# A change to a kernel

A Trainium2 kernel in raw Bass. Each change is traced through the code before it is run; then its result is given, and at the end why.

## The inputs

From the reference program:

~~~python
D_MODEL = 1024
BATCH = 1
SEQ = 512
DEPTH = 1
DEC_BATCH = 1
DEC_SEQ = 1024
PAST_LEN = 128
GRID_W = 64
HEAD_DIM = 64
N_Q_HEADS = 8
N_KV_HEADS = 2
Q_PER_KV = N_Q_HEADS // N_KV_HEADS
ATTN_WIDTH = N_Q_HEADS * HEAD_DIM
KV_WIDTH = N_KV_HEADS * HEAD_DIM
POOL_WINDOWS = (2, 4, 8, 16)
N_POOL_GROUPS = len(POOL_WINDOWS)
POOL_WIDTH = D_MODEL - ATTN_WIDTH
POOL_GROUP_DIM = POOL_WIDTH // N_POOL_GROUPS
MIX_WIDTH = ATTN_WIDTH + POOL_WIDTH
IN_WIDTH = ATTN_WIDTH + 2 * KV_WIDTH + POOL_WIDTH
D_FF = 4 * D_MODEL
Q_BLOCK = 128
ROPE_THETA = 10000.0
EPS = 1e-6
kernel_name = "hymba_attn_pool_encoder"
_drawn_inputs = setup_inputs
def setup_inputs(seed: int = 0) -> dict:
    key = jax.random.key(seed)
    ks = jax.random.split(key, 13)
    f32 = jnp.float32
    def nrm(k, shape, scale):
        return jax.random.normal(k, shape, f32) * scale
    return {
        "x_prompt": nrm(ks[0], (BATCH, SEQ, D_MODEL), 1.0),
        "x_sample": nrm(ks[1], (DEC_BATCH, DEC_SEQ, D_MODEL), 1.0),
        "norm1_g": 1.0 + nrm(ks[2], (DEPTH, D_MODEL), 0.05),
        "w_in": nrm(ks[3], (DEPTH, D_MODEL, IN_WIDTH), D_MODEL ** -0.5),
        "q_norm_g": 1.0 + nrm(ks[4], (DEPTH, HEAD_DIM), 0.05),
        "k_norm_g": 1.0 + nrm(ks[5], (DEPTH, HEAD_DIM), 0.05),
        "w_pool": nrm(ks[6], (DEPTH, N_POOL_GROUPS, POOL_GROUP_DIM, POOL_GROUP_DIM), POOL_GROUP_DIM ** -0.5),
        "pool_scale": 1.0 + nrm(ks[7], (DEPTH, POOL_WIDTH), 0.1),
        "w_out": nrm(ks[8], (DEPTH, MIX_WIDTH, D_MODEL), MIX_WIDTH ** -0.5),
        "norm2_g": 1.0 + nrm(ks[9], (DEPTH, D_MODEL), 0.05),
        "w_up": nrm(ks[10], (DEPTH, D_MODEL, D_FF), D_MODEL ** -0.5),
        "w_down": nrm(ks[11], (DEPTH, D_FF, D_MODEL), D_FF ** -0.5),
    }
def setup_inputs(seed=0):
    import zlib
    import numpy as np
    out = dict(_drawn_inputs(seed))
    spreads = {}
    factors = {'q_norm_g': 8.0, 'k_norm_g': 8.0}
    for name, (base, spread) in spreads.items():
        noise = np.random.default_rng([zlib.crc32(name.encode()), seed]).standard_normal(out[name].shape)
        drawn = base * np.exp(spread * noise) if base else spread * noise
        out[name] = __import__('jax').numpy.asarray(drawn.astype(out[name].dtype))
    for name, factor in factors.items():
        out[name] = (out[name] * factor).astype(out[name].dtype)
    return out
~~~

## The kernel

This version passes the check below. Parts that the changes do not touch are left out, as marked.

~~~python
from contextlib import ExitStack
import numpy as np
import concourse.bass as bass
from concourse import mybir
ALU = mybir.AluOpType
ACT = mybir.ActivationFunctionType
AX = mybir.AxisListType
F32 = mybir.dt.float32
F32R = mybir.dt.float32r
P = 128
D = 1024
KT = D // P
# ... lines 13 to 20 left out
INW = QKVW + GROUPS * P
SEQ_P, SEQ_S = 512, 1024
T = SEQ_P + SEQ_S
# ... lines 24 to 32 stand in the diff
SCALE = HEAD ** -0.5
THETA = 10000.0
GRID_W = 64
# ... lines 36 to 38 left out
def hybrid_layer(nc, x, g1, w_in, gqk, w_pool, pool_scale, w_out, g2, w_up, w_down,
                 ident_d, rope_d, edge_d, y):
    with ExitStack() as ctx:
        def sem(name):
            return ctx.enter_context(nc.semaphore(name))
        def at(name, off, shape, dt=F32):
            return nc.alloc_sbuf_tensor_at(name, [P] + shape, dt, offset=BASE + off)
# ... lines 46 to 62 left out
        X = M
        concat = at("concat", X, [KT, T])
        h2hi = at("h2hi", X, [KT, T], F32R)
# ... lines 66 to 73 left out
        R = X + 24576 + 4 * GROUPS * UPW
# ... lines 75 to 77 left out
        S = R + 43008
# ... lines 79 to 83 left out
        xin = at("xin", W, [2, D])
        xs = at("xs", W + 8192, [D])
# ... lines 86 to 88 left out
        KB = [at("KB0", W, [NKV, SEQ_P], F32R), at("KB1", S + 14336, [NKV, SEQ_S], F32R)]
# ... lines 90 to 98 left out
        woraw = at("woraw", S + 98304, [KT, D])
# ... lines 100 to 104 left out
        h2lo = at("h2lo", R, [KT, T], F32R)
        R2 = R + 49152
        wohi = at("wohi", R2, [KT, D], F32R)
        wolo = at("wolo", R2 + 32768, [KT, D], F32R)
# ... lines 109 to 129 stand in the diff
        g1_in = sem("g1_in")
        gqk_in = sem("gqk_in")
        pool_in = sem("pool_in")
# ... lines 133 to 151 left out
        u_done = sem("u_done")
        u_saved = sem("u_saved")
        qk_copied = sem("qk_copied")
        qk_squared = sem("qk_squared")
        v_hi = sem("v_hi")
        v_lo = sem("v_lo")
        qk_summed = sem("qk_summed")
        msqk_done = sem("msqk_done")
        rsqk_done = sem("rsqk_done")
        qn_done = sem("qn_done")
        qg_done = sem("qg_done")
        cos_done = sem("cos_done")
        sin_done = sem("sin_done")
        rope_done = sem("rope_done")
        qkT_done = sem("qkT_done")
        qkT_saved = sem("qkT_saved")
# ... lines 168 to 203 left out
        out_done = sem("out_done")
        x2_done = sem("x2_done")
        x2_stored = [sem(f"x2_stored{i}") for i in range(2)]
        ss2_done = sem("ss2_done")
        ms2_done = sem("ms2_done")
        rs2_done = sem("rs2_done")
        xs2_done = sem("xs2_done")
        xT2_done = sem("xT2_done")
# ... lines 212 to 228 stand in the diff
        FIRST = 1
        block = ctx.enter_context(nc.Block())
        STEPS, GRP = 8, 4
        class Seq:
# ... lines 233 to 245 left out
            def out(self, pair, idx, half):
                return NQ * self.n + pair * self.per * self.halves + idx + half * (self.n == 0)
# ... lines 248 to 296 left out
        def unit_columns(m):
            g, b = m // NB, m % NB
            s = min(b, 1)
# ... lines 300 to 305 stand in the diff
                sp.wait_ge(xs_done, t - 1)
                sp.dma_start(xin[:, i], x[bass.ds(t * P, P)]).then_inc(x_in[i], 16)
            sp.dma_start(xin[:, 0], x[0:P]).then_inc(x_in[0], 16)
# ... lines 309 to 326 left out
            def load_rope(t, i):
                sp.wait_ge(cos_done, FIRST + t - 1)
                sp.wait_ge(sin_done, FIRST + t - 1)
                sp.dma_start(rope[:, i], rope_d[bass.ds(t, 1)].rearrange("a p c h -> (a p) c h")
                             ).then_inc(rope_in[i], 16)
            with sp.Fori(2, TT // 2) as h:
# ... lines 333 to 345 left out
            sp.wait_ge(u_done, FIRST + TT // 2)
            sp.wait_ge(qkT_saved, FIRST + TT)
# ... lines 348 to 351 left out
            def move_out(s, pair, idx, half):
                n = s.out(pair, idx, half)
                a, b = half * 64, (1 - half) * 64
                sp.wait_ge(o_copied, n + 1)
                sp.dma_start(o_part[a:a + 64], o_full[b:b + 64, half]).then_inc(o_moved[half], 16)
            for pair in range(NQ // 2):
                if pair < NKV:
                    double_k(1, pair)
                for half in range(2):
                    move_out(seqs[0], pair, 0, half)
            with sp.Fori(0, NQ // 2 - 1) as pair:
# ... lines 363 to 369 left out
            sp.dma_start(g2b[:], g2.partition_broadcast(P)).then_inc(g2_in, 16)
            sp.wait_ge(wo_hi, KT)
# ... lines 372 to 378 stand in the diff
                    sp.wait_ge(x2_done, FIRST + t + i + 1)
                    sp.dma_start(y[bass.ds((t + i) * P, P)], x2in[:, i]).then_inc(x2_stored[i], 16)
                for i in range(2):
                    sp.wait_ge(x2_stored[i], t * 8 + 16)
                    sp.wait_ge(xs2_done, FIRST + t + i + 1)
                    sp.dma_start(x2in[:, i], x[bass.ds((t + i + 2) * P, P)]).then_inc(x2_in[i], 16)
            for i in range(2):
                sp.wait_ge(x2_done, FIRST + TT - 1 + i)
                sp.dma_start(y[(TT - 2 + i) * P:(TT - 1 + i) * P], x2in[:, i]).then_inc(x2_stored[i], 16)
# ... lines 388 to 425 stand in the diff
                for k in range(KT):
                    mm = pe.transpose(psw[:, k * P:(k + 1) * P], xs[:, k * P:(k + 1) * P], ident[:])
                mm.then_inc(xT_done, 1)
            def project_qkv(t, i):
                buf, tok = i // 2, (i % 2) * P
                pe.wait_ge(hT_lo, t + 1)
                pe.wait_ge(qk_copied, FIRST + t)
                for out, c0, c1 in ((ps[:, 2, :], 0, 512), (ps[:, 3, 0:QKVW - 512], 512, QKVW)):
                    if c0:
                        pe.wait_ge(v_lo, FIRST + t)
                    for k in range(KT):
                        if i == 0 and c0 == 0:
                            pe.wait_ge(wi_lo, k + 1)
                        mm = three(out, hThi[buf][:, k, tok:tok + P], hTlo[buf][:, k, tok:tok + P],
                                   wihi[:, k, c0:c1], wilo[:, k, c0:c1], k == 0, k == KT - 1)
                mm.then_inc(qkv_done, 1)
            def project_u(p, buf, between):
                pe.wait_ge(u_saved, FIRST + p)
                pe.wait_ge(wi_u_lo, KT)
                for g in range(GROUPS):
                    between(g)
                    c0 = QKVW + g * P
                    for k in range(KT):
                        mm = three(ps[:, 4 + g // 2, (g % 2) * 256:(g % 2) * 256 + 256],
                                   wihi[:, k, c0:c0 + P], wilo[:, k, c0:c0 + P],
                                   hThi[buf][:, k, :], hTlo[buf][:, k, :], k == 0, k == KT - 1)
                mm.then_inc(u_done, 1)
            def transpose_qk(t, i):
                pe.wait_ge(rope_done, FIRST + t + 1)
                pe.wait_ge(qkT_saved, FIRST + t)
                for j in range(5):
                    mm = pe.transpose(psw[:, 3072 + j * P:3072 + (j + 1) * P],
                                      roped[:, i % 2, 2 * j:2 * j + 2].rearrange("p h d -> p (h d)"), ident[:])
                mm.then_inc(qkT_done, 1)
            def project_block(n, last):
                for i in range(4):
# ... lines 462 to 465 left out
                    if i % 2:
                        def between(g):
                            if g == 2:
                                transpose_qk(t - 1, i - 1)
                            if last and i == 3:
                                first_scores(g)
                        project_u(n * 2 + i // 2, i // 2, between)
                        transpose_qk(t, i)
            def scores(s, pair, idx, u):
                g = s.group(pair, idx, u)
                half = u // 2 if s.n == 0 else 0
                if u % (GRP // s.halves) == 0:
                    pe.wait_ge(q_lo[s.n], s.out(pair, idx, half) - NQ * s.n + 1)
# ... lines 479 to 482 left out
                for h in range(2):
# ... lines 484 to 489 left out
                    mm = pe.matmul(out, q, KB[s.n][:, bass.ds(kv, 1), key0:key0 + 512].rearrange("p a c -> p (a c)"),
                                   start=False, stop=True)
                mm.then_inc(s_done, 1)
            def transpose_p(s, pair, idx, k):
                half = s.half_of(idx, k) if s.n == 0 else 0
# ... lines 495 to 498 left out
                for qt in range(4):
                    u, c0 = (qt, 0) if s.n else (2 * half + qt // 2, (qt % 2) * 512)
                    c0 += (k % s.kts) * P
                    mm = pe.transpose(ps[:, 4 + k % 3, qt * P:(qt + 1) * P],
# ... lines 503 to 543 left out
            def first_scores(u):
                if u == 0:
                    pe.wait_ge(hT_lo, TT)
                if u == 1:
                    pe.wait_ge(qk_copied, FIRST + TT)
                    pe.wait_ge(v_lo, FIRST + TT)
# ... lines 550 to 557 left out
            pe.wait_ge(u_saved, FIRST + TT // 2)
            pe.wait_ge(qkT_saved, FIRST + TT)
# ... lines 560 to 570 left out
            def project_out(t, i):
                pe.wait_ge(c_lo, t + 1)
                if not isinstance(t, int) or t >= 2:
                    pe.wait_ge(x2_done, FIRST + t - 1)
                for k in range(KT):
                    if isinstance(t, int) and t == 0:
                        pe.wait_ge(wo_hi, k + 1)
                    for c in (chi, clo):
                        for h in range(2):
                            pe.matmul(ps[:, 2 * i + h], c[:, i, k], wohi[:, k, h * 512:(h + 1) * 512],
                                      start=(k == 0 and c is chi), stop=False)
                for k in range(KT):
                    if isinstance(t, int) and t == 0:
                        pe.wait_ge(wo_lo, k + 1)
                    for h in range(2):
                        mm = pe.matmul(ps[:, 2 * i + h], chi[:, i, k], wolo[:, k, h * 512:(h + 1) * 512],
                                       start=False, stop=(k == KT - 1))
                mm.then_inc(out_done, 1)
            def transpose_x2(t):
                pe.wait_ge(xs2_done, FIRST + t + 1)
                pe.wait_ge(h2_lo, FIRST + t)
                for k in range(KT):
                    mm = pe.transpose(psw[:, 2048 + k * P:2048 + (k + 1) * P], xs2[:, k * P:(k + 1) * P], ident[:])
                mm.then_inc(xT2_done, 1)
            project_out(0, 0)
            with pe.Fori(0, TT // 2 - 1) as h2:
                t = h2 * 2 + 1
                for i in range(2):
                    project_out(t + i, (1 + i) % 2)
# ... lines 600 to 649 stand in the diff
            def square_x(t, i):
                act.wait_ge(x_in[i], 16 * (t // 2) + 16)
                act.wait_ge(msx_done, t)
                act.wait_ge(ssx_done, t)
                act.activation(junk[:], xin[:, i], ACT.Square, scale=D ** -0.5, accum_out=ssx[:]).then_inc(ssx_done, 1)
            def split_hT(t, i):
                act.wait_ge(xT_done, t + 1)
                copy(hThi[i // 2][:, :, (i % 2) * P:(i % 2) * P + P],
                     psw[:, 0:D].rearrange("p (k c) -> p k c", k=KT)).then_inc(hT_hi, 1)
            def split_wi(k):
                act.wait_ge(w_in_in[k], 16)
                copy(wihi[:, k, 0:QKVW], wraw[:, k, 0:QKVW]).then_inc(wi_hi, 1)
            def split_wi_u(k):
                act.wait_ge(w_u_in[k // (KT // 2)], 16)
                copy(wihi[:, k, QKVW:], wraw[:, k, QKVW:]).then_inc(wi_u_hi, 1)
            def save_qkT(t):
                act.wait_ge(qkT_done, FIRST + t + 1)
                copy(QT[:, :, bass.ds(t * P, P)], psw[:, 3072:3072 + 5 * P].rearrange("p (j c) -> p j c", j=5)
                     ).then_inc(qkT_saved, 1)
# ... lines 669 to 682 left out
            def split_k(seg, kv):
                c0, n = SEQS[seg]
                act.wait_ge(qkT_saved, FIRST + (c0 + n) // P)
                act.wait_ge(ssx_done, TT)
                a = kv * 64
                copy(KA[seg][a:a + 64, kv], QT[a:a + 64, 4, c0:c0 + n]).then_inc(k_hi, 1)
            def split_q(s, pair, idx, unit):
                j = s.job(pair, idx)
                half = s.half_of(idx, unit * s.kts)
# ... lines 692 to 750 left out
            def copy_out(s, pair, idx, half):
                n = s.out(pair, idx, half * (s.n == 0))
                last = s.kts * (half + 1) if s.n == 0 else STEPS
# ... lines 754 to 773 left out
            def split_wo(k):
                act.wait_ge(wo_in[k // 4], 16)
                copy(wohi[:, k], woraw[:, k]).then_inc(wo_hi, 1)
            def attend(s, pair, last=False):
                for idx in range(s.per):
                    for k in range(STEPS):
# ... lines 780 to 796 left out
                        if last and idx == 2 and k % 2 == 0:
                            split_d(k // 2)
                        if last and idx == 1 and k == 6:
# ... lines 800 to 802 left out
            act.wait_ge(u_done, FIRST + TT // 2)
# ... lines 804 to 810 left out
            with act.Fori(0, NQ // 2 - 1) as pair:
# ... lines 812 to 815 left out
            def split_c(t, i):
                if not isinstance(t, int) or t >= 2:
                    act.wait_ge(out_done, t - 1)
                copy(chi[:, i], concat[:, :, bass.ds(t * P, P)]).then_inc(c_hi, 1)
            def square_x2(t, i):
                act.wait_ge(x2_done, FIRST + t + 1)
                act.wait_ge(ms2_done, t)
                act.wait_ge(ss2_done, t)
                act.activation(junk2[:], x2in[:, i], ACT.Square, scale=D ** -0.5, accum_out=ssx[:]).then_inc(ss2_done, 1)
            def split_h2(t):
# ... lines 826 to 835 stand in the diff
                split_wo(k)
            split_c(1, 1)
# ... lines 838 to 844 stand in the diff
                    split_c(t + i + 1, i % 2)
                    square_x2(t + i, (1 + i) % 2)
                    split_h2(t + i - 1)
# ... lines 848 to 879 stand in the diff
                dve.wait_ge(rsx_done, t + 1)
                dve.wait_ge(xT_done, t)
                dve.scalar_tensor_tensor(xs[:], xin[:, i], rsx[:, 0:1], g1b[:], ALU.mult, ALU.mult
                                         ).then_inc(xs_done, 1)
            def split_hT(t, i):
                dve.wait_ge(hT_hi, t + 1)
                c0 = (i % 2) * P
                minus(hTlo[i // 2][:, :, c0:c0 + P], psw[:, 0:D].rearrange("p (k c) -> p k c", k=KT),
                      hThi[i // 2][:, :, c0:c0 + P]).then_inc(hT_lo, 1)
            def split_wi(k):
                dve.wait_ge(wi_hi, k + 1)
                minus(wilo[:, k, 0:QKVW], wraw[:, k, 0:QKVW], wihi[:, k, 0:QKVW]).then_inc(wi_lo, 1)
            def split_wi_u(k):
                dve.wait_ge(wi_u_hi, k + 1)
                minus(wilo[:, k, QKVW:], wraw[:, k, QKVW:], wihi[:, k, QKVW:]).then_inc(wi_u_lo, 1)
# ... lines 895 to 914 left out
            def split_q(pair, unit):
# ... lines 916 to 918 left out
                minus(Qs[b:b + 64, slot], QT[a:a + 64, pair, 0:SEQ_P], Qs[a:a + 64, slot]).then_inc(q_lo[0], 1)
# ... lines 920 to 928 left out
            def project_block(n, last):
                for i in range(4):
                    t = n * 4 + i
                    dve.wait_ge(v_hi, t + 1)
                    minus(V[:, bass.ds(t, 1), :, HEAD:].rearrange("p a v d -> p (a v) d"),
                          ps[:, 3, P:2 * P].rearrange("p (v d) -> p v d", v=NKV),
                          V[:, bass.ds(t, 1), :, 0:HEAD].rearrange("p a v d -> p (a v) d")).then_inc(v_lo, 1)
# ... lines 936 to 1034 left out
            with dve.Fori(0, NQ // 2 - 1) as pair:
                attend(seqs[1], pair)
            attend(seqs[1], NQ // 2 - 1, True)
            def split_c(t, i):
                dve.wait_ge(c_hi, t + 1)
                minus(clo[:, i], concat[:, :, bass.ds(t * P, P)], chi[:, i]).then_inc(c_lo, 1)
            def residual(t, i):
                dve.wait_ge(out_done, t + 1)
                dve.wait_ge(x2_in[i], 16 * (t // 2) + 16)
                dve.tensor_tensor(x2in[:, i], x2in[:, i], psw[:, i * 1024:(i + 1) * 1024], ALU.add
                                  ).then_inc(x2_done, 1)
            def scale_x2(t, i):
                dve.wait_ge(rs2_done, t + 1)
                dve.wait_ge(xT2_done, t)
                dve.scalar_tensor_tensor(xs2[:], x2in[:, i], rsx[:, 0:1], g2b[:], ALU.mult, ALU.mult
                                         ).then_inc(xs2_done, 1)
            def split_h2(t):
# ... lines 1052 to 1060 stand in the diff
            split_c(0, 0)
            split_wo(1)
            save_z(10)
            split_wo(2)
            save_z(11)
            for k in range(3, KT):
                split_wo(k)
            split_c(1, 1)
# ... lines 1069 to 1075 stand in the diff
                    split_c(t + i + 1, i % 2)
                    residual(t + i, (1 + i) % 2)
                    split_h2(t + i - 1)
                    scale_x2(t + i, (1 + i) % 2)
            residual(TT - 1, 1)
# ... lines 1081 to 1115 stand in the diff
                pool.sem_inc(count, FIRST)
            pool.memset(mexp[:], -0.5)
# ... lines 1118 to 1120 left out
            def rsqrt_mean(out, tmp, total, eps, started, done, n):
                pool.tensor_tensor(tmp, total, eps, ALU.add).then_inc(started, 1)
# ... lines 1123 to 1132 left out
            pool.tensor_scalar(gqkb[:, 0:NQ], gqkb[:, 0:NQ], SCALE, 1.0, ALU.mult, ALU.mult
# ... lines 1134 to 1137 left out
            def window_step(k):
# ... lines 1139 to 1143 left out
                if m <= g:
                    size = n + 2 * PAD - (2 << m) + 1
                    src = up[:, g, UP0[s]:UP0[s] + n + 2 * PAD] if m == 0 else sw[(m + 1) % 2][:]
                    pool.tensor_tensor(sw[m % 2][:, 0:size], src[:, 0:size], src[:, 1 << m:(1 << m) + size],
                                       ALU.add).then_inc(win_step, 1)
# ... lines 1149 to 1155 left out
                pool.tensor_scalar(sums, sums, 1.0 / w, 1.0, ALU.mult, ALU.mult).then_inc(win_done, 1)
# ... lines 1157 to 1160 left out
            def project_block(n, last):
                for i in range(4):
# ... lines 1163 to 1165 left out
                    pool.wait_ge(qk_summed, FIRST + t + 1)
                    pool.wait_ge(qn_done, FIRST + t)
# ... lines 1168 to 1207 left out
            def add_out(n, normalized):
                half = n % 2
# ... lines 1210 to 1214 left out
                if n >= OUTS - 2:
                    pool.wait_ge(d_lo, GROUPS * NB)
                pool.wait_ge(o_copied, n + 1)
                pool.wait_ge(o_moved[half], 16 * (n // 2 + 1))
                pool.tensor_tensor(concat[a:a + 64, pair, c0:c0 + 512], o_full[a:a + 64, half],
                                   o_part[a:a + 64], ALU.add).then_inc(o_saved, 1)
                pool.wait_ge(o_saved, n + 1)
            def split_d(m):
# ... lines 1223 to 1225 left out
                pool.tensor_tensor(dlo[:, m % 4], up[:, g, c0:c0 + 512], dhi[:, m % 4].bitcast(F32),
                                   ALU.subtract).then_inc(d_lo, 1)
# ... lines 1228 to 1230 left out
            pool.wait_ge(u_saved, FIRST + TT // 2)
            pool.wait_ge(u_done, FIRST + TT // 2)
            for s in seqs:
                for pair in range(NQ // 2):
                    for idx in range(s.per):
                        nxt, nxt2, nxt3 = (later_job(s, pair, idx, a) for a in (1, 2, 3))
                        n, g = s.out(pair, idx, 0), s.group(pair, idx, 0)
                        if nxt:
                            normalize(*nxt, 1)
                            normalize(*nxt, 2)
                        if n and n < OUTS - 1:
                            add_out(n - 1, min(g + GRP + 3, GROUPS_ALL))
                        if nxt:
                            normalize(*nxt, 3)
# ... lines 1245 to 1251 left out
                        elif nxt:
# ... lines 1253 to 1256 left out
            for m in range(4, GROUPS * NB):
# ... lines 1258 to 1260 left out
            def norm_x2(t):
                pool.wait_ge(ss2_done, t + 1)
                pool.wait_ge(xs2_done, FIRST + t)
# ... lines 1264 to 1269 stand in the diff
    inv = (f32(THETA) ** (-np.arange(n_freq, dtype=f32) / f32(n_freq))).astype(f32)
    out = []
    for _, n in SEQS:
# ... lines 1273 to 1287 left out
def kernel(x_prompt, x_sample, norm1_g, w_in, q_norm_g, k_norm_g, w_pool, pool_scale, w_out,
           norm2_g, w_up, w_down):
# ... lines 1290 to 1317 left out
~~~

## The check

Each version is built for the chip and then run in the instruction-level simulator with its race detector on. The run must end, and the outputs must be finite and agree with the reference within bounds. A version can fail by a data race, a semaphore race, a deadlock, NaN or inf, wrong values, a read of memory that it has not written, or a refusal by the build. The simulator fills memory that was never written with NaN and refuses most reads of bytes that still belong to an earlier tile. The race detector takes semaphore waits and drains, with what follows from them, as order. Queue order serves between TensorE's matmuls and transposes, except in the row-tile case below; on another engine it does not order a compute instruction's write after an earlier compute instruction's read, whatever the distance. It also counts as data races, when nothing orders them, two engines on one PSUM bank and 32-partition quadrant, reads included; two matmuls from different row tiles of one tiling mode into one bank and quadrant; and two Pool instructions in which different Q7 cores both read or both write the same 16 partitions, the cores being counted from each operand's start partition. A wait on an engine's compute instruction covers its earlier compute instructions. Most reads of SBUF or PSUM bytes last written under another tensor's name are refused, padding included.

## Change 1, to the kernel above

~~~diff
--- before.py
+++ after.py
@@ -24,9 +24,9 @@
 TT = T // P
 NB = T // 512
 FF = 4 * D
-FC = 256
-FT = FC // P
+FC = P
 NCH = FF // FC
+STEPS_F = NCH // 2
 PAD = 8
 WINDOW_STEPS = 2 * sum(g + 2 for g in range(GROUPS))
 EPS = 1e-6
@@ -109,21 +109,25 @@
         C = R2 + 65536
         chi = at("chi", C, [2, KT, P], F32R)
         clo = at("clo", C + 8192, [2, KT, P], F32R)
-        junk2 = at("junk2", C + 57344, [D])
         xs2 = at("xs2", C + 16384, [D])
         g2b = at("g2b", C + 20480, [D])
-        x2in = at("x2in", C + 49152, [2, D])
+        junk2 = at("junk2", C + 24576, [D])
+        x2in = at("x2in", C + 28672, [2, D])
+        SLOTS = 7
         yacc = at("yacc", R2, [TT, D])
-        wdhi = at("wdhi", R2 + 49152, [FT, D], F32R)
-        wdlo = at("wdlo", R2 + 57344, [FT, D], F32R)
-        hid_hi = at("hid_hi", C, [3, FT, 512], F32R)
-        hid_lo = at("hid_lo", C + 12288, [3, FT, 512], F32R)
-        wuhi = at("wuhi", C + 24576, [KT, FC], F32R)
-        wulo = at("wulo", C + 32768, [KT, FC], F32R)
-        wuraw = at("wuraw", C + 40960, [KT, FC])
-        wdraw = at("wdraw", C + 49152, [FT, D])
-        relu = at("relu", C + 57344, [512])
-        hsq = at("hsq", C + 59392, [512])
+        wd_at = [R2 + 49152 + 4096 * i for i in range(4)] + [C + 4096 * i for i in range(3)]
+        wdhi = [at(f"wdhi{i}", wd_at[i], [512], F32R) for i in range(SLOTS)]
+        wdlo = [at(f"wdlo{i}", wd_at[i] + 2048, [512], F32R) for i in range(SLOTS)]
+        wd_t2 = at("wd_t2", wd_at[2] + 2048, [512])
+        hidhi = at("hidhi", C + 12288, [SLOTS, 256], F32R)
+        hidlo = at("hidlo", C + 19456, [SLOTS, 256], F32R)
+        hraw = at("hraw", C + 26624, [8, 256])
+        wuhi = [at(f"wuhi{f}", C + 36864 + 4096 * f, [KT, P], F32R) for f in range(2)]
+        wulo = [at(f"wulo{f}", C + 45056 + 4096 * f, [KT, P], F32R) for f in range(2)]
+        wuraw = [at(f"wuraw{f}", C + 53248 + 4096 * f, [KT, P]) for f in range(2)]
+        wdraw = [at(f"wdraw{f}", C + 53248 + 4096 * f, [2, 512]) for f in range(2)]
+        A11, A12, A22, S1, S3, S2, S4, A21 = range(8)
+        HID = (A11, A12, S2, S3, S1, A22, S4)
         ps = ctx.enter_context(nc.psum_tensor("ps", [P, 8, 512], F32))
         psw = ps[:].rearrange("p b c -> p (b c)")
         ident_in = sem("ident_in")
@@ -212,17 +216,19 @@
         h2_hi = sem("h2_hi")
         h2_lo = sem("h2_lo")
         y_in = [sem(f"y_in{b}") for b in range(NB)]
-        wu_in = sem("wu_in")
-        wd_in = sem("wd_in")
+        wu_in = [sem(f"wu_in{f}") for f in range(2)]
+        wd_in = [sem(f"wd_in{f}") for f in range(2)]
         wu_hi = sem("wu_hi")
         wu_lo = sem("wu_lo")
+        wd_sum = sem("wd_sum")
         wd_hi = sem("wd_hi")
         wd_lo = sem("wd_lo")
         up_done = sem("up_done")
         relu_done = sem("relu_done")
-        sq_done = sem("sq_done")
-        hid_hi_done = sem("hid_hi_done")
-        hid_lo_done = sem("hid_lo_done")
+        raw_done = sem("raw_done")
+        hid_sum = sem("hid_sum")
+        hid_hi = sem("hid_hi")
+        hid_lo = sem("hid_lo")
         down_done = sem("down_done")
         acc_done = sem("acc_done")
         y_out = sem("y_out")
@@ -300,6 +306,18 @@
             return g, b, pool_pos(s) + b * 512 - SEQS[s][0]
         def pool_pos(s):
             return UP0[s] + PAD
+        OPENS = (0, 1, 3)
+        GATHER = (0, 1, 0, 2, 0, 2, 0)
+        QUARTERS = ((0, 0), (0, 0), (1, 0), (1, 1), (1, 1), (1, 0), (0, 1))
+        def gather_banks(b, o):
+            k = (b + GATHER[o]) % 3 * 2
+            return ps[:, k:k + 2]
+        def acc_quarter(b, half, h):
+            t = 4 * b + 2 * half
+            return yacc[:, t:t + 2, h * 512:(h + 1) * 512]
+        def y_quarter(b, half, h):
+            t = 4 * b + 2 * half
+            return y[t * P:(t + 2) * P, h * 512:(h + 1) * 512].rearrange("(q p) n -> p q n", p=P)
         @block.sync
         def _(sp):
             def load_x(t, i):
@@ -372,7 +390,8 @@
             sp.wait_ge(wo_lo, KT)
             for i in range(2):
                 sp.dma_start(x2in[:, i], x[i * P:(i + 1) * P]).then_inc(x2_in[i], 16)
-            sp.dma_start(wuraw[:], w_up[0]).then_inc(wu_in, 16)
+            for f in range(2):
+                sp.dma_start(wuraw[f][:], w_up[f]).then_inc(wu_in[f], 16)
             with sp.Fori(0, TT // 2 - 1) as h:
                 t = h * 2
                 for i in range(2):
@@ -388,38 +407,44 @@
             def reload(b):
                 sp.dma_start(yacc[:, 4 * b:4 * b + 4],
                              y[b * 512:(b + 1) * 512].rearrange("(t p) n -> p t n", p=P)).then_inc(y_in[b], 16)
+            def load_wd(n):
+                for f in range(2):
+                    sp.wait_ge(wu_lo, 2 * n + f + 1)
+                    sp.dma_start(wdraw[f][:], w_down[bass.ds((2 * n + f) * P, P)].rearrange("p (h n) -> p h n", h=2)
+                                 ).then_inc(wd_in[f], 16)
+            def load_wu(n):
+                for f in range(2):
+                    sp.wait_ge(wd_lo, SLOTS * (n - 1) + 5 + 2 * f)
+                    sp.dma_start(wuraw[f][:], w_up[bass.ds(2 * n + f, 1)].rearrange("a p k f -> (a p) k f")
+                                 ).then_inc(wu_in[f], 16)
+            load_wd(0)
             sp.wait_ge(out_done, TT)
             reload(0)
             sp.wait_ge(xs2_done, FIRST + TT)
             sp.wait_ge(x2_stored[0], 8 * TT)
             sp.wait_ge(x2_stored[1], 8 * TT)
-            sp.dma_start(wdraw[:], w_down[0:FC].rearrange("(f p) n -> p f n", p=P)).then_inc(wd_in, 16)
             reload(1)
             reload(2)
-            with sp.Fori(1, NCH) as c:
-                sp.wait_ge(wu_hi, c)
-                sp.wait_ge(wu_lo, c)
-                sp.dma_start(wuraw[:], w_up[bass.ds(c, 1)].rearrange("a p k f -> (a p) k f")).then_inc(wu_in, 16)
-                sp.wait_ge(wd_hi, c)
-                sp.wait_ge(wd_lo, c)
-                sp.dma_start(wdraw[:], w_down[bass.ds(c * FC, FC)].rearrange("(f p) n -> p f n", p=P)
-                             ).then_inc(wd_in, 16)
-            for b in range(NB - 1):
-                sp.wait_ge(acc_done, (NCH - 1) * TT + 4 * (b + 1))
-                sp.dma_start(y[b * 512:(b + 1) * 512].rearrange("(t p) n -> p t n", p=P),
-                             yacc[:, 4 * b:4 * b + 4]).then_inc(y_out, 16)
-            for t in range(TT - 4, TT):
-                sp.wait_ge(acc_done, (NCH - 1) * TT + t + 1)
-                sp.dma_start(y[t * P:(t + 1) * P], yacc[:, t]).then_inc(y_out, 16)
-            sp.wait_ge(y_out, 16 * (NB - 1 + 4))
+            load_wu(1)
+            with sp.Fori(1, STEPS_F - 1) as n:
+                load_wd(n)
+                load_wu(n + 1)
+            load_wd(STEPS_F - 1)
+            for b in range(NB):
+                for half, h in ((0, 0), (1, 1), (1, 0), (0, 1)):
+                    last = max(o for o in range(SLOTS) if QUARTERS[o] == (half, h))
+                    sp.wait_ge(acc_done, SLOTS * (NB * (STEPS_F - 1) + b + 1) + last + 1)
+                    sp.dma_start(y_quarter(b, half, h), acc_quarter(b, half, h)).then_inc(y_out, 16)
+            sp.wait_ge(y_out, 16 * 4 * NB)
         @block.tensor
         def _(pe):
-            for count in (u_done, down_done, qkT_done):
+            for count in (u_done, qkT_done):
                 pe.sem_inc(count, FIRST)
-            def three(out, w_hi, w_lo, m_hi, m_lo, start, stop):
-                pe.matmul(out, w_hi, m_hi, start=start, stop=False)
-                pe.matmul(out, w_hi, m_lo, start=False, stop=False)
-                return pe.matmul(out, w_lo, m_hi, start=False, stop=stop)
+            pe.sem_inc(down_done, SLOTS)
+            def three(out, w_hi, w_lo, m_hi, m_lo, start, stop, resumed=False):
+                pe.matmul(out, w_hi, m_hi, start=start, stop=False, skip_group_check=resumed)
+                pe.matmul(out, w_hi, m_lo, start=False, stop=False, skip_group_check=resumed)
+                return pe.matmul(out, w_lo, m_hi, start=False, stop=stop, skip_group_check=resumed)
             def transpose_x(t):
                 pe.wait_ge(xs_done, t + 1)
                 pe.wait_ge(hT_lo, t)
@@ -600,50 +625,55 @@
                     transpose_x2(t + i - 1)
             project_out(TT - 1, 1)
             transpose_x2(TT - 2)
-            def up_block(c, b, between=None):
-                pe.wait_ge(h2_lo, FIRST + 4 * (b + 1))
+            def up_block(c, b, f):
+                m = c * NB + b
+                if isinstance(c, int) and c == 0:
+                    pe.wait_ge(h2_lo, FIRST + 4 * (b + 1))
                 if b == 0:
-                    pe.wait_ge(wu_lo, c + 1)
-                for f in range(FT):
-                    n = (c * NB + b) * FT + f
-                    if not isinstance(n, int) or n >= 2:
-                        pe.wait_ge(relu_done, n - 1)
-                    for k in range(KT):
-                        mm = three(ps[:, 6 + f], wuhi[:, k, f * P:(f + 1) * P], wulo[:, k, f * P:(f + 1) * P],
-                                   h2hi[:, k, b * 512:(b + 1) * 512], h2lo[:, k, b * 512:(b + 1) * 512],
-                                   k == 0, k == KT - 1)
-                    mm.then_inc(up_done, 1)
-                    if between and f == 0:
-                        between()
-            def down_block(c, b):
-                pe.wait_ge(hid_lo_done, FIRST + (c * NB + b + 1) * FT)
+                    pe.wait_ge(wu_lo, 2 * c + f + 1)
+                if not (isinstance(m, int) and m == 0):
+                    pe.wait_ge(relu_done, 2 * m + f - 1)
+                for k in range(KT):
+                    mm = three(ps[:, 6 + f], wuhi[f][:, k], wulo[f][:, k],
+                               h2hi[:, k, b * 512:(b + 1) * 512], h2lo[:, k, b * 512:(b + 1) * 512],
+                               k == 0, k == KT - 1)
+                mm.then_inc(up_done, 1)
+            def down_product(c, b, o):
+                m = c * NB + b
                 if b == 0:
-                    pe.wait_ge(wd_lo, c + 1)
-                for t in range(4 * b, 4 * b + 4):
-                    n = c * TT + t
-                    if not isinstance(n, int) or n >= 3:
-                        pe.wait_ge(acc_done, n - 2)
-                    tok = (t % 4) * P
-                    for h in range(2):
-                        for f in range(FT):
-                            mm = three(ps[:, 2 * (t % 3) + h],
-                                       hid_hi[:, b, f, tok:tok + P], hid_lo[:, b, f, tok:tok + P],
-                                       wdhi[:, f, h * 512:(h + 1) * 512], wdlo[:, f, h * 512:(h + 1) * 512],
-                                       f == 0, f == FT - 1)
-                    mm.then_inc(down_done, 1)
-            def mlp_chunk(c, between=None):
-                up_block(c, 0, between)
-                up_block(c, 1)
-                down_block(c, 0)
-                up_block(c, 2)
-                down_block(c, 1)
-                down_block(c, 2)
-            mlp_chunk(0, lambda: transpose_x2(TT - 1))
-            with pe.Fori(1, NCH) as c:
+                    pe.wait_ge(wd_lo, SLOTS * c + o + 1)
+                if o == 0:
+                    pe.wait_ge(hid_lo, 2 * m + 1)
+                if o == 2:
+                    pe.wait_ge(hid_lo, 2 * m + 2)
+                pe.wait_ge(acc_done, SLOTS * m + (2, 6, SLOTS + 1, SLOTS, SLOTS + 3, SLOTS + 4, SLOTS + 5)[o])
+                banks = gather_banks(b, o)
+                for j in range(2):
+                    tok = slice(j * P, (j + 1) * P)
+                    mm = three(banks[:, j], hidhi[:, HID[o], tok], hidlo[:, HID[o], tok], wdhi[o][:], wdlo[o][:],
+                               o in OPENS, True, o not in OPENS)
+                mm.then_inc(down_done, 1)
+            def mlp_chunk(c, last=False):
+                for b in range(NB):
+                    nxt = (c, b + 1) if b + 1 < NB else None if last else (c + 1, 0)
+                    if nxt:
+                        up_block(*nxt, 0)
+                    for o in range(3):
+                        down_product(c, b, o)
+                    if nxt:
+                        up_block(*nxt, 1)
+                    for o in range(3, SLOTS):
+                        down_product(c, b, o)
+            up_block(0, 0, 0)
+            transpose_x2(TT - 1)
+            up_block(0, 0, 1)
+            mlp_chunk(0)
+            with pe.Fori(1, STEPS_F - 1) as c:
                 mlp_chunk(c)
+            mlp_chunk(STEPS_F - 1, True)
         @block.scalar
         def _(act):
-            for count in (qk_copied, u_saved, qkT_saved, hid_hi_done):
+            for count in (qk_copied, u_saved, qkT_saved):
                 act.sem_inc(count, FIRST)
             def copy(out, in_, **kw):
                 return act.activation(out, in_, ACT.Copy, **kw)
@@ -826,10 +856,11 @@
                 act.wait_ge(xT2_done, t + 1)
                 copy(h2hi[:, :, bass.ds(t * P, P)], psw[:, 2048:3072].rearrange("p (k c) -> p k c", k=KT)
                      ).then_inc(h2_hi, 1)
-            def split_wu(c):
-                act.wait_ge(wu_in, 16 * c + 16)
-                act.wait_ge(up_done, FT * NB * c)
-                copy(wuhi[:], wuraw[:]).then_inc(wu_hi, 1)
+            def hi_wu(c, f):
+                act.wait_ge(wu_in[f], 16 * c + 16)
+                if not (isinstance(c, int) and c == 0):
+                    act.wait_ge(up_done, 2 * (NB * c - 1) + f + 1)
+                copy(wuhi[f][:], wuraw[f][:]).then_inc(wu_hi, 1)
             act.wait_ge(z_act, GROUPS)
             split_c(0, 0)
             for k in range(3, KT):
@@ -838,7 +869,8 @@
             act.wait_ge(z_dve, GROUPS * NB - GROUPS)
             act.wait_ge(o_saved, OUTS)
             square_x2(0, 0)
-            split_wu(0)
+            hi_wu(0, 0)
+            hi_wu(0, 1)
             with act.Fori(0, TT // 2 - 1) as h2:
                 t = h2 * 2 + 1
                 for i in range(2):
@@ -848,32 +880,72 @@
             square_x2(TT - 1, 1)
             split_h2(TT - 2)
             split_h2(TT - 1)
-            def hidden(c, b):
-                for f in range(FT):
-                    n = (c * NB + b) * FT + f
-                    act.wait_ge(up_done, n + 1)
-                    act.wait_ge(sq_done, FIRST + n)
-                    act.wait_ge(hid_hi_done, FIRST + n)
-                    act.activation(relu[:], ps[:, 6 + f], ACT.Relu).then_inc(relu_done, 1)
-                    act.wait_ge(relu_done, n + 1)
-                    act.activation(hid_hi[:, b, f], relu[:], ACT.Square).then_inc(hid_hi_done, 1)
-            def mlp_chunk(c, last):
-                hidden(c, 0)
-                act.wait_ge(wd_in, 16 * c + 16)
-                act.wait_ge(down_done, FIRST + TT * c)
-                copy(wdhi[:], wdraw[:]).then_inc(wd_hi, 1)
-                hidden(c, 1)
-                hidden(c, 2)
-                if not last:
-                    split_wu(c + 1)
+            def square_relu(c, b, f):
+                n = (c * NB + b) * 2 + f
+                act.wait_ge(up_done, n + 1)
+                out = hraw[:, A11::A21 - A11] if f == 0 else hraw[:, A12:A22 + 1]
+                act.activation(out, ps[:, 6 + f].rearrange("p (a c) -> p a c", a=2), ACT.Relu).then_inc(relu_done, 1)
+                act.wait_ge(relu_done, n + 1)
+                act.activation(out, out, ACT.Square).then_inc(raw_done, 1)
+            def hi_blocks(c, b):
+                m = c * NB + b
+                act.wait_ge(raw_done, 2 * m + 2)
+                act.wait_ge(down_done, SLOTS * m + 6)
+                copy(hidhi[:, A11:S1], hraw[:, A11:S1]).then_inc(hid_hi, 1)
+            def hi_sums(c, b):
+                m = c * NB + b
+                act.wait_ge(hid_sum, 4 * m + 4)
+                act.wait_ge(down_done, SLOTS * m + SLOTS)
+                copy(hidhi[:, S1:], hraw[:, S1:A21]).then_inc(hid_hi, 1)
+            def hi_wd(c, o):
+                if isinstance(c, int) and c == 0:
+                    act.wait_ge(out_done, TT)
+                else:
+                    act.wait_ge(down_done, SLOTS * NB * c + o + 1)
+                if o in (0, 1, 6):
+                    act.wait_ge(wd_in[o > 0], 16 * c + 16)
+                else:
+                    act.wait_ge(wd_sum, 4 * c + {3: 1, 2: 2, 5: 3, 4: 4}[o])
+                src = {0: wdraw[0][:, 0], 1: wdraw[1][:, 0], 2: wd_t2[:], 3: wdraw[0][:, 1],
+                       4: wdraw[0][:, 0], 5: wdraw[1][:, 0], 6: wdraw[1][:, 1]}[o]
+                copy(wdhi[o][:], src).then_inc(wd_hi, 1)
+            def mlp_chunk(c, last=False):
+                for b in range(NB):
+                    nxt = (c, b + 1) if b + 1 < NB else None if last else (c + 1, 0)
+                    hi_sums(c, b)
+                    if nxt:
+                        square_relu(*nxt, 0)
+                        if b == 1 and not last:
+                            hi_wu(c + 1, 0)
+                        if b == 2:
+                            for o in range(3):
+                                hi_wd(c + 1, o)
+                        square_relu(*nxt, 1)
+                        if b == 1 and not last:
+                            hi_wu(c + 1, 1)
+                        if b == 2:
+                            for o in (3, 4):
+                                hi_wd(c + 1, o)
+                        hi_blocks(*nxt)
+                        if b == 2:
+                            for o in (5, 6):
+                                hi_wd(c + 1, o)
             act.wait_ge(ss2_done, TT)
-            with act.Fori(0, NCH - 1) as c:
-                mlp_chunk(c, False)
-            mlp_chunk(NCH - 1, True)
+            square_relu(0, 0, 0)
+            hi_wd(0, 0)
+            square_relu(0, 0, 1)
+            hi_blocks(0, 0)
+            for o in range(1, SLOTS):
+                hi_wd(0, o)
+            mlp_chunk(0)
+            with act.Fori(1, STEPS_F - 1) as c:
+                mlp_chunk(c)
+            mlp_chunk(STEPS_F - 1, True)
         @block.vector
         def _(dve):
-            for count in (qk_summed, qn_done, sq_done, v_lo, h2_lo, x2_done, xs2_done, rope_done, cos_done, hid_lo_done):
+            for count in (qk_summed, qn_done, v_lo, h2_lo, x2_done, xs2_done, rope_done, cos_done):
                 dve.sem_inc(count, FIRST)
+            dve.sem_inc(acc_done, SLOTS)
             def minus(out, a, b):
                 return dve.tensor_tensor(out, a, b.bitcast(F32), ALU.subtract)
             def scale_x(t, i):
@@ -1052,9 +1124,9 @@
                 dve.wait_ge(h2_hi, t + 1)
                 minus(h2lo[:, :, bass.ds(t * P, P)], psw[:, 2048:3072].rearrange("p (k c) -> p k c", k=KT),
                       h2hi[:, :, bass.ds(t * P, P)]).then_inc(h2_lo, 1)
-            def split_wu(c):
-                dve.wait_ge(wu_hi, c + 1)
-                minus(wulo[:], wuraw[:], wuhi[:]).then_inc(wu_lo, 1)
+            def lo_wu(c, f):
+                dve.wait_ge(wu_hi, 2 * c + f + 1)
+                minus(wulo[f][:], wuraw[f][:], wuhi[f][:]).then_inc(wu_lo, 1)
             dve.wait_ge(pv_done, seqs[1].turn(NQ // 2, 0, 0))
             save_z(8)
             split_wo(0)
@@ -1069,7 +1141,8 @@
             dve.wait_ge(g2_in, 16)
             residual(0, 0)
             scale_x2(0, 0)
-            split_wu(0)
+            lo_wu(0, 0)
+            lo_wu(0, 1)
             with dve.Fori(0, TT // 2 - 1) as h2:
                 t = h2 * 2 + 1
                 for i in range(2):
@@ -1081,35 +1154,64 @@
             split_h2(TT - 2)
             scale_x2(TT - 1, 1)
             split_h2(TT - 1)
-            def hidden(c, b):
-                for f in range(FT):
-                    n = (c * NB + b) * FT + f
-                    dve.wait_ge(relu_done, n + 1)
-                    dve.wait_ge(hid_lo_done, FIRST + n)
-                    dve.tensor_tensor(hsq[:], relu[:], relu[:], ALU.mult).then_inc(sq_done, 1)
-                    dve.wait_ge(sq_done, FIRST + n + 1)
-                    dve.wait_ge(hid_hi_done, FIRST + n + 1)
-                    minus(hid_lo[:, b, f], hsq[:], hid_hi[:, b, f]).then_inc(hid_lo_done, 1)
-            def accumulate(c, b):
-                dve.wait_ge(y_in[b], 16)
-                for t in range(4 * b, 4 * b + 4):
-                    dve.wait_ge(down_done, FIRST + c * TT + t + 1)
-                    r = (t % 3) * 1024
-                    dve.tensor_tensor(yacc[:, t], yacc[:, t], psw[:, r:r + 1024], ALU.add).then_inc(acc_done, 1)
-            def mlp_chunk(c, last):
-                hidden(c, 0)
-                dve.wait_ge(wd_hi, c + 1)
-                minus(wdlo[:], wdraw[:], wdhi[:]).then_inc(wd_lo, 1)
-                hidden(c, 1)
-                accumulate(c, 0)
-                hidden(c, 2)
-                accumulate(c, 1)
-                if not last:
-                    split_wu(c + 1)
-                accumulate(c, 2)
-            with dve.Fori(0, NCH - 1) as c:
-                mlp_chunk(c, False)
-            mlp_chunk(NCH - 1, True)
+            def lo_blocks(c, b):
+                dve.wait_ge(hid_hi, 2 * (c * NB + b) + 1)
+                minus(hidlo[:, A11:S1], hraw[:, A11:S1], hidhi[:, A11:S1]).then_inc(hid_lo, 1)
+            def lo_sums(c, b):
+                dve.wait_ge(hid_hi, 2 * (c * NB + b) + 2)
+                minus(hidlo[:, S1:], hraw[:, S1:A21], hidhi[:, S1:]).then_inc(hid_lo, 1)
+            def sum_hid(c, b, k):
+                m = c * NB + b
+                dve.wait_ge(raw_done, 2 * m + (1 if k == 0 else 2))
+                if k >= 2:
+                    dve.wait_ge(hid_sum, 4 * m + k)
+                out, x1, x2, op = ((S3, A11, A21, ALU.subtract), (S1, A21, A22, ALU.add),
+                                   (S2, S1, A11, ALU.subtract), (S4, A12, S2, ALU.subtract))[k]
+                dve.tensor_tensor(hraw[:, out], hraw[:, x1], hraw[:, x2], op).then_inc(hid_sum, 1)
+            def lo_wd(c, o):
+                dve.wait_ge(wd_hi, SLOTS * c + o + 1)
+                src = {0: wdraw[0][:, 0], 1: wdraw[1][:, 0], 2: wd_t2[:], 3: wdraw[0][:, 1],
+                       4: wdraw[0][:, 0], 5: wdraw[1][:, 0], 6: wdraw[1][:, 1]}[o]
+                minus(wdlo[o][:], src, wdhi[o][:]).then_inc(wd_lo, 1)
+            def accumulate(c, b, o):
+                m = c * NB + b
+                if isinstance(c, int) and c == 0:
+                    dve.wait_ge(y_in[b], 16)
+                dve.wait_ge(down_done, SLOTS * (m + 1) + o + 1)
+                if o in (1, 4):
+                    dve.wait_ge(acc_done, SLOTS * (m + 1) + o)
+                q = acc_quarter(b, *QUARTERS[o])
+                dve.tensor_tensor(q, q, gather_banks(b, o), ALU.add).then_inc(acc_done, 1)
+            def mlp_chunk(c, last=False):
+                for b in range(NB):
+                    nxt = (c, b + 1) if b + 1 < NB else None if last else (c + 1, 0)
+                    lo_blocks(c, b)
+                    for k in (1, 2, 3):
+                        sum_hid(c, b, k)
+                    if b == 2 and not last:
+                        lo_wu(c + 1, 1)
+                    lo_sums(c, b)
+                    for o in range(3):
+                        accumulate(c, b, o)
+                    if nxt:
+                        sum_hid(*nxt, 0)
+                    if b == 0:
+                        for o in range(3, SLOTS):
+                            lo_wd(c, o)
+                    if b == 1 and not last:
+                        lo_wu(c + 1, 0)
+                    if b == 2 and not last:
+                        for o in range(3):
+                            lo_wd(c + 1, o)
+                    for o in range(3, SLOTS):
+                        accumulate(c, b, o)
+            sum_hid(0, 0, 0)
+            for o in range(3):
+                lo_wd(0, o)
+            mlp_chunk(0)
+            with dve.Fori(1, STEPS_F - 1) as c:
+                mlp_chunk(c)
+            mlp_chunk(STEPS_F - 1, True)
         @block.gpsimd
         def _(pool):
             for count in (msqk_done, sin_done):
@@ -1264,6 +1366,24 @@
                 rsqrt_mean(rsx[:], msx[:], ssx[:], epsx[:], ms2_done, rs2_done, t)
             with pool.Fori(0, TT) as t:
                 norm_x2(t)
+            def sum_wd(c):
+                b11, b12, b21, b22 = (wdraw[f][:, h] for f, h in ((0, 0), (0, 1), (1, 0), (1, 1)))
+                for f in range(2):
+                    pool.wait_ge(wd_in[f], 16 * c + 16)
+                pool.tensor_tensor(b12, b22, b12, ALU.subtract).then_inc(wd_sum, 1)
+                pool.wait_ge(wd_sum, 4 * c + 1)
+                if isinstance(c, int) and c == 0:
+                    pool.wait_ge(out_done, TT)
+                else:
+                    pool.wait_ge(down_done, SLOTS * NB * c + 3)
+                pool.tensor_tensor(wd_t2[:], b12, b11, ALU.add).then_inc(wd_sum, 1)
+                pool.wait_ge(wd_sum, 4 * c + 2)
+                pool.wait_ge(wd_lo, SLOTS * c + 2)
+                pool.tensor_tensor(b21, b21, wd_t2[:], ALU.subtract).then_inc(wd_sum, 1)
+                pool.tensor_tensor(b11, b22, wd_t2[:], ALU.subtract).then_inc(wd_sum, 1)
+            sum_wd(0)
+            with pool.Fori(1, STEPS_F) as c:
+                sum_wd(c)
 def rope_tables():
     f32 = np.float32
     n_freq = HEAD // 4
~~~

### Trace

1. The hunks in order, no judgement.
 - Constants: `FC = P`, so NCH = 32; `STEPS_F` = 16.
 - SBUF plan: `junk2`, `x2in` move; seven `wdhi`/`wdlo` slots, `wd_t2`, `hidhi`, `hidlo`, `hraw`, paired `wu*` and `wdraw`.
 - Semaphores: paired `wu_in`, `wd_in`; new `wd_sum`, `raw_done`, `hid_sum`, `hid_hi`, `hid_lo`.
 - Tables: `OPENS`, `GATHER`, `QUARTERS`; bank pairs from PSUM banks 0-5.
 - SP: `load_wd`, `load_wu`, reloads, quarter stores.
 - PE: `up_block` per f into banks 6 and 7, `down_product` with seven products.
 - ACT: `hi_wu`, `square_relu`, `hi_blocks`, `hi_sums`, `hi_wd`.
 - DVE: `lo_wu`, `lo_blocks`, `lo_sums`, `sum_hid`, `lo_wd`, `accumulate`.
 - Pool: `sum_wd` over wdraw and `wd_t2`.

2. Is the seven-product algebra right? Pool makes T3 = B22-B12 in b12, T2 = T3+B11, then b21 = B21-T2 and b11 = B22-T2 = B12-B11. With `HID = (A11, A12, S2, S3, S1, A22, S4)` the products are A11·B11, A12·B21, S2·T2, S3·T3, S1·T1, A22·(B21-T2), S4·B22. Gather 0 grows P1, P1+P6, +P5, +P3; gather 2 holds P7 and then P7-P4. Quarter (0,0) gets P1+P2, (1,0) gets U2 and P7-P4, (1,1) gets P7 and U2+P5, and (0,1) gets the last sum of gather 0. Each is the right quarter of the product.

3. Are the hidden slices right? `hraw[:, A11::A21 - A11]` is 0::7 over 8, slots 0 and 7, the two token halves for f = 0. `hraw[:, A12:A22 + 1]` is slots 1 and 2 for f = 1. Both destinations hold 2 × 256, matching the 512 columns of a bank. Correct.

4. PSUM accumulation: gather banks for block 0 are pairs 0, 2, 4. Products outside `OPENS` continue with start=False in a bank that the earlier product opened, so the bits remain set. The Trainium skill's PSUM page allows a synchronised read of a partial sum in mid-group. For o = 2 the wait is `acc_done >= 7m + 8`: acc_done starts at 7, so DVE has drained o = 0 of this block. For o = 4 it is 7m+10, draining o = 2; for o = 5, 7m+11, draining o = 3; for o = 6, 7m+12, draining o = 4. These readers and writers are ordered.

5. Sizes, offsets from C: wd slots 4-6 at 0-12288, hidhi to 19456, hidlo to 26624, hraw 26624-34816, wuhi 36864-45056, wulo to 53248, wuraw/wdraw to 61440. The old top was hsq at 59392+2048 = 61440. No growth.

6. Who used the hraw bytes before? `x2in = at("x2in", C + 28672, [2, D])` covers 28672-36864; x2in[:, 1] starts at 32768. hraw slot 7 is at 26624 + 7·1024 = 33792, inside x2in[:, 1]. Its last readers are DVE `scale_x2(TT - 1, 1)` and the final store `sp.dma_start(y[(TT - 2 + i) * P:...], x2in[:, i]).then_inc(x2_stored[i], 16)`.
 The first writer is ACT `square_relu(0, 0, 0)`. Before it ACT waits for `ss2_done` TT and `up_done` 1, with the earlier split_h2 waits. The DVE reader is covered: xs2_done leads to the transposes, then to `xT2_done`, which split_h2(TT-1) awaits. Is the DMA reader covered? Only SP waits for `x2_stored` at 8·TT, after load_wd(0) and before reload(1). `up_done` 1 depends on `h2_lo >= FIRST + 4`, `wu_lo >= 1` and the relevant PE order; none follows the final DMA's completion. No printed wait orders ACT's write after that store. In the old layout x2in lay under wdraw, loaded by SP after those very waits. This is an unordered DMA read against an ACT write.

7. wd_t2 lifetime. `wd_t2 = at("wd_t2", wd_at[2] + 2048, [512])` has exactly the bytes of `wdlo[2]`. Pool writes it as sum 2, then does
 `pool.wait_ge(wd_lo, SLOTS * c + 2)`, `b21 = b21 - wd_t2`, `b11 = b22 - wd_t2`.
 DVE's `lo_wd(c, 2)` reads wd_t2 and writes wdlo[2] in place. Is that write held until Pool's two reads finish? Its only wait is `wd_hi >= 7c + 3`. ACT's `hi_wd(c, 2)` needs `wd_sum >= 4c + 2`, met before either later Pool subtraction. For c = 0: DVE runs lo_wd 0, 1, 2 in a row; lo_wd 1 raises wd_lo to 2 and releases Pool, while lo_wd 2 needs only wd_hi = 3. Nothing reaches wd_sum 3 or 4. So DVE overwrites wd_t2 while Pool may be reading it. A middle step, c = 7, has the same: lo_wd(7, 0..2) run together, with wd_hi 52 and no wait on wd_sum 31 or 32. This is a second unordered pair, also risking wrong b11 values or a read under the wrong name.

8. The refill of wd_t2: for c = 1 Pool waits `down_done >= 24`; the count starts at 7, so 17 products of step 0 are done, through o = 2 of block 2. That is the last use of wdlo[2]. The refill closes; only step 7's direction is open.

9. Raw buffer reuse: load_wd waits `wu_lo >= 2n+f+1`, and lo_wu follows hi_wu, so both readers of wuraw are done. load_wu(1) waits `wd_lo >= 5` and `>= 7`; wdraw[0] is last read by lo_wd 4, wdraw[1] by lo_wd 6. Pool's reads precede these through wd_sum 4, which hi_wd 4 awaits. Closed.

10. yacc and the other wd slots: reload(0) and hi_wd(0, 0) wait `out_done` TT, so wohi, wolo and chi are free for them. Quarter stores wait for each quarter's last accumulate: o = 1, 4, 5, 6. Closed.

11. Deadlock around the start: sum 3 waits wd_lo 2, which needs wd_hi 2, fed by hi_wd 0 and 1, gated by wd_in and `out_done` only. hi_wd 4 waits wd_sum 4, after Pool's last subtraction. DVE runs lo_blocks(0, 0) before lo_wd 3, and hi_blocks comes before hi_wd 1 on ACT. Progress exists.

12. Weighing: the arithmetic and the refill waits look right. Two missing orderings stand: hraw over x2in against the final store DMA, met first, and wdlo[2] over wd_t2 against Pool. Both lack a semaphore path on every schedule, and the detector should report the first. A refused stale-name read by Pool is possible but later. The forecast is a data race.

Verdict before the run: it fails with a data race (chance of passing: 4 in 100).

### Result

The version failed with a data race.

~~~text
RaceCondition: Single-core race (core 0)
WRITE(hraw_136) without proper synchronization with prior op READ(x2in_117) that updates x2_stored1 to 96, but this WRITE only waited on x2_stored1 >= 80. The prior op is SDMA packets on HWDGE queue of SP (qSPDynamicHW) engines 0,1,2,3,4,5,6,7,8,9,10,11,12,13,14,15 (#100 on engine 0).
Prior Instruction I-357 :  SP DMACopy wait:S[x2_done]>=13 out=[dt.float32@out_y_set+1441792:[[1024, 128], [1, 1024]]] in=[dt.float32@x2in_117_set+1024:[[2048, 128], [1, 1024]]] queue=qSPDynamicHW mode=Copy oob_is_err=True cce_op=AluOpType.bypass single_packet=False ant_dge_precooked=True  update:S[x2_stored1]+=16
Current Instruction I-5064 : ACT Activation wait:S[up_done]>=1 out=[dt.float32@hraw_136_set:[[2048, 128], [1792, 2], [1, 256]]] in=[dt.float32@ps_set+3072:[[4096, 128], [1, 512]], 0, 1, 0] func=ActivationFunctionType.Relu  update:S[relu_done]++1
~~~

## Trying a fix

Step 6 found this: I-5064 is `square_relu(0, 0, 0)`, I-357 the last `x2in[:, 1]` store, 96 is 8 * TT. ACT needs both `x2_stored` waits, as slot 2 lies in `x2in[:, 0]`. Step 7's pair needs `wd_sum` 4c+4 before `lo_wd(c, 2)`.

~~~diff
--- before.py
+++ after.py
@@ -932,4 +932,6 @@
                                 hi_wd(c + 1, o)
             act.wait_ge(ss2_done, TT)
+            for i in range(2):
+                act.wait_ge(x2_stored[i], 8 * TT)
             square_relu(0, 0, 0)
             hi_wd(0, 0)
@@ -1171,4 +1173,6 @@
             def lo_wd(c, o):
                 dve.wait_ge(wd_hi, SLOTS * c + o + 1)
+                if o == 2:
+                    dve.wait_ge(wd_sum, 4 * c + 4)
                 src = {0: wdraw[0][:, 0], 1: wdraw[1][:, 0], 2: wd_t2[:], 3: wdraw[0][:, 1],
                        4: wdraw[0][:, 0], 5: wdraw[1][:, 0], 6: wdraw[1][:, 1]}[o]
~~~

Six stores per `x2in` slot bring each count to 96, and none depends on the first `relu`. DVE's later `hraw` writes follow ACT through `raw_done`. The `wd_sum` wait covers both Pool reads of `wd_t2`; Pool needs only `wd_lo` 7c+2, raised by `lo_wd` 0 and 1 before it, so no cycle forms. No space is added. The remaining risk is a fault later in the loop that the early stop hid, or the numerical bounds. Chance of passing: 82 in 100.

The patched version passed the check.

The run confirms that the waits added for both faults satisfy the check; no run tested either hunk alone, and the patched version was not run on a chip. The patch cures step 6's fault and orders step 7's pair. DVE, in order, now cannot start `lo_wd(c, 2)` or anything after it until Pool's last two subtractions end. "Pool needs only `wd_lo` 7c+2" is false: `sum_wd` also waits on `wd_in`, `wd_sum` and `out_done` or `down_done`, none of which needs `lo_wd(c, 2)`.

## Why change 1 failed

In the passing kernel `x2in` lay exactly under `wdraw`, which SP loaded only after its own waits for `8 * TT`. Those waits guard SP's later loads, not a compute engine's write.

The deciding rule is the Trainium skill's on DMA: only the full completion count shows that a transfer has landed. On a chip nothing holds ACT back either, so the stored rows, later reloaded into `yacc`, could be corrupted. Whether the two overlap in time there is not run.

The trace in hindsight. Step 6 decided it, naming the right pair, the right bytes and the missing wait.

The message settles step 6 only. Step 7's second fault, `lo_wd(c, 2)` overwriting `wd_t2` while Pool may still read it, stands in the failing code, but no run showed it fail. The patched version does not have it: `dve.wait_ge(wd_sum, 4 * c + 4)` for `o == 2` puts Pool's last two subtractions first. Step 11's order of the start still holds with that wait, since `lo_wd` 0 and 1 release Pool before DVE reaches it.

To carry over. When a change moves a buffer under a new name, list the DMAs that may still read or write the old bytes, and check that each first write of those bytes under the new name comes after a wait, on its own engine or through a chain, for the count that shows each such DMA complete. A wait on the queue that used to refill those bytes does not cover a compute engine that now writes them, unless that engine waits for something that follows it.
